# A change to a kernel

A Trainium2 kernel in raw Bass. Each change is traced through the code before it is run; then its result is given, and at the end why.

## The inputs

From the reference program:

~~~python
D_MODEL = 1024
BATCH = 1
SEQ = 1024
DEPTH = 1
MIX_WIDTH = D_MODEL
HEAD_DIM = 64
ATT_WIDTH = MIX_WIDTH // 2
ATT_HEADS = ATT_WIDTH // HEAD_DIM
IDX_HEADS = 4
IDX_DIM = HEAD_DIM
TOPK_MAX = 256
Q_BLOCK = 128
ROPE_THETA = 10000.0
INDEXER_SCALE = (IDX_HEADS ** -0.5) * (IDX_DIM ** -0.5)
SSD_WIDTH = MIX_WIDTH - ATT_WIDTH
SSD_HEAD_DIM = 64
SSD_HEADS = SSD_WIDTH // SSD_HEAD_DIM
SSD_GROUPS = 2
D_STATE = 64
CONV_WIDTH = 4
CONV_CH = SSD_WIDTH + 2 * SSD_GROUPS * D_STATE
CHUNK = 128
N_GROUPS_MOE = 4
EXPERTS_PER_GROUP = 4
N_EXPERTS = N_GROUPS_MOE * EXPERTS_PER_GROUP
TOP_K_IN_GROUP = 2
EXPERT_FF = 256
ALPHA = (2 * DEPTH) ** 0.25
BETA = (8 * DEPTH) ** -0.25
LN_EPS = 1e-5
IN_SPLIT_SIZES = (ATT_WIDTH, HEAD_DIM, HEAD_DIM, IDX_HEADS * IDX_DIM, IDX_DIM, IDX_HEADS, SSD_WIDTH, CONV_CH, SSD_HEADS)
IN_WIDTH = sum(IN_SPLIT_SIZES)
IN_SPLIT_POINTS = tuple(int(v) for v in np.cumsum(IN_SPLIT_SIZES)[:-1])
DEPTH_2 = 2
GRID_W = 64
NA_WIN_H = 8
NA_WIN_W = 16
def setup_inputs(seed=0):
    out = dict(first_inputs(seed))
    for name, value in second_inputs(seed + 1).items():
        if name != "x":
            out[name + "_2"] = value
    return out
def setup_inputs(seed=0):
    import zlib
    import numpy as np
    out = dict(_drawn_inputs(seed))
    spreads = {}
    factors = {'b_route_group': 5.802, 'b_route_expert': 5.144, 'swa_sink_2': 8.0, 'mla_q_norm_2': 2.681}
    for name, (base, spread) in spreads.items():
        noise = np.random.default_rng([zlib.crc32(name.encode()), seed]).standard_normal(out[name].shape)
        drawn = base * np.exp(spread * noise) if base else spread * noise
        out[name] = jnp.asarray(drawn.astype(out[name].dtype))
    for name, factor in factors.items():
        out[name] = (out[name] * factor).astype(out[name].dtype)
    return out
~~~

## The kernel

This version passes the check below. Parts that the changes do not touch are left out, as marked.

~~~python
from contextlib import ExitStack
import numpy as np
import concourse.bass as bass
from concourse import mybir
F32 = mybir.dt.float32
F32R = mybir.dt.float32r
U32 = mybir.dt.uint32
ALU = mybir.AluOpType
ACT = mybir.ActivationFunctionType
AX = mybir.AxisListType
P = 128
S = 1024
D = 1024
T = S // P
KD = D // P
HALF = 512
BANK = 512
HEADS = 8
HD = 64
# ... lines 20 to 25 left out
EXPERTS = 16
# ... lines 27 to 32 left out
ROPE_CHUNKS = 8
XBC_CHUNKS = 6
LAYERS = 2
RMS_EPS = 1e-6
GRID_W = 64
GRID_H = S // GRID_W
NA_HEADS = 4
NA_H = 8
NA_W = 16
# ... lines 42 to 44 left out
MLA_D = 96
SWA_HEADS = 6
CAP = 128
HIDE = -1e30
# ... lines 49 to 53 left out
        self.before = None
# ... lines 55 to 57 left out
        self.book = book
        self.names = names + (("moved",) if meanwhile else ())
        self.meanwhile = meanwhile
    def __enter__(self):
        book = self.book
# ... lines 63 to 67 left out
        block = self.opened.enter_context(nc.Block(no_gpsimd_drain=False))
        old = book.before.sems if book.before else []
        @block.sync
        def _(sp):
            for s in old:
                sp.sem_clear(s)
            for to, what in self.meanwhile:
                sp.dma_start(to, what).then_inc(self.sems[-1], 16)
        self.block = block
# ... lines 77 to 82 left out
            def _(sp):
                sp.wait_ge(self.sems[-1], 16 * len(self.meanwhile))
# ... lines 85 to 87 left out
        self.book.before = self
# ... lines 89 to 96 left out
def tile(t, size=P):
    return slice(t * size, (t + 1) * size)
def spread(ap, shape):
    return ap.unsqueeze(len(shape) - 1).broadcast_to(shape)
def turn(book, ps, ident, rows, turned, width, gain=None, meanwhile=()):
    nc = book.nc
    chunks = width // P
    groups = [(c, h) for c in range(chunks) for h in range(2)]
# ... lines 105 to 138 left out
def root_mean_squares(book, rows, segments, eps, stats, junk, source=None, meanwhile=()):
# ... lines 140 to 148 left out
            def _(sp):
                for n in range(T // 2):
                    sp.dma_start(rows[:, tile(n, 2), :], source[:, tile(n, 2), :]).then_inc(rows_in[n], 16)
# ... lines 152 to 189 left out
        (gain, gain_from), (shift, shift_from) = gain, shift
# ... lines 191 to 214 left out
        def _(pool):
            pool.wait_ge(consts_in, 32)
            for t in by_pool:
                pool.wait_ge(centred, t + 1)
                nc.gpsimd.tensor_tensor(rows[:, t, :], rows[:, t, :], gain[:, :], ALU.mult).then_inc(pool_gained, 1)
                pool.wait_ge(pool_gained, t + 1)
                nc.gpsimd.tensor_tensor(rows[:, t, :], rows[:, t, :], shift[:, :], ALU.add).then_inc(pool_shifted, 1)
        @block.scalar
        def _(act):
            act.wait_ge(moments, 1)
            nc.scalar.activation(root, var, ACT.Sqrt).then_inc(roots, 1)
# ... lines 226 to 236 left out
def turn_split(book, ps, ident, rows, high, low, width, gain=None):
    nc = book.nc
    groups = [(c, h) for c in range(width // P) for h in range(2)]
    with Stage(book, "turned_full", "high_ready", "low_ready") as (block, full, high_ready, low_ready):
        @block.tensor
        def _(pe):
            for g, (c, h) in enumerate(groups):
                if g >= 8:
                    pe.wait_ge(low_ready, g - 7)
                for j in range(4):
                    last = nc.tensor.transpose(ps[:, g % 8, tile(j)], rows[:, 4 * h + j, tile(c)], ident[:, :])
                last.then_inc(full, 1)
# ... lines 249 to 273 left out
def rotate(book, ps, turner, cos, sin, raw, chunks, parts=P):
    nc = book.nc
    order, chunks = chunks, len(chunks)
    with ExitStack() as ctx, Stage(book, "turned_full", "cos_done", "sin_done", "rotated") as (
            block, full, cos_done, sin_done, rotated):
        by_cos = ctx.enter_context(nc.sbuf_tensor(f"by_cos{book.count}", [P, 2, S], F32))
        by_sin = ctx.enter_context(nc.sbuf_tensor(f"by_sin{book.count}", [P, 2, S], F32))
# ... lines 281 to 290 left out
        def _(pool):
            for n in range(chunks):
                if n >= 2:
                    pool.wait_ge(rotated, n - 1)
                nc.gpsimd.tensor_tensor(by_cos[0:parts, n % 2, :], raw[0:parts, order[n], :], cos[0:parts, :],
                                        ALU.mult).then_inc(cos_done, 1)
        @block.vector
        def _(dve):
            for n in range(chunks):
                dve.wait_ge(full, n + 1)
                if n >= 2:
                    dve.wait_ge(rotated, n - 1)
                nc.vector.tensor_tensor(by_sin[0:parts, n % 2, :],
                                        ps[0:parts, 2 * (n % 4):2 * (n % 4) + 2, :].rearrange("p a b -> p (a b)"),
                                        sin[0:parts, :], ALU.mult).then_inc(sin_done, 1)
                dve.wait_ge(cos_done, n + 1)
# ... lines 307 to 313 stand in the diff
    count = [len([1 for m, _ in groups if m == n]) for n in range(N)]
    first = [sum(count[:n]) for n in range(N)]
    by_act = [items[n]["add"] is not None or g % 2 == 0 for g, (n, _) in enumerate(groups)]
    def copied(eng, act_copied, dve_copied, g):
        if by_act[g]:
            eng.wait_ge(act_copied, sum(by_act[:g + 1]))
        else:
# ... lines 321 to 329 stand in the diff
        turned = sb("turned", [P, 4, BANK])
        top = sb("top", [P, 4])
        less = sb("less", [P, 4])
        total = sb("total", [P, 4])
        sunk = sb("sunk", [P, 4])
        over = sb("over", [P, 4])
# ... lines 336 to 341 stand in the diff
                item = items[n]
                if n >= 2:
                    pe.wait_ge(probs_ready, n - 1)
                for h in range((item["keys"] + BANK - 1) // BANK):
# ... lines 346 to 375 left out
        def _(act):
            def exponentials(n):
# ... lines 378 to 384 left out
                source = logits[:, n % 2, 0:item["keys"]] if item["add"] is not None else raw(n)
                nc.scalar.activation(probs[:, n % 2, 0:item["keys"]], source, ACT.Exp, scale=scale,
                                     bias=less[:, s4], accum_out=total[:, s4]).then_inc(probs_ready, 1)
# ... lines 388 to 391 left out
            for n, item in enumerate(items):
                for j in range(count[n]):
                    g = first[n] + j
                    if by_act[g]:
                        act.wait_ge(turned_full, g + 1)
                        if g >= 4:
                            act.wait_ge(values_used, g - 3)
                        w = min(4, item["keys"] // P - 4 * j) * P
                        nc.scalar.activation(turned[:, g % 4, 0:w], ps[:, 4 + g % 2, 0:w],
                                             ACT.Copy).then_inc(act_copied, 1)
                if n + 2 < N:
                    exponentials(n + 2)
        @block.vector
        def _(dve):
            chain = Chain(dve, steps)
# ... lines 407 to 412 stand in the diff
                    dve.wait_ge(sink_done, n - 3)
                m = top[:, n % 4:n % 4 + 1]
                if item["add"] is not None:
                    chain.step(nc.vector.tensor_tensor_reduce(
                        logits[:, n % 2, 0:item["keys"]], raw(n), item["add"], 1.0, -3e38, ALU.add, ALU.max, m))
                else:
                    chain.step(nc.vector.tensor_reduce(m, raw(n), AX.X, ALU.max))
                if item["sink"] is not None:
                    chain.step(nc.vector.tensor_scalar(m, m, scale, item["sink"], ALU.mult, ALU.max))
                nc.vector.tensor_scalar(less[:, n % 4:n % 4 + 1], m, -1.0 if item["sink"] is not None else -scale,
                                        None, ALU.mult).then_inc(logits_ready, 1)
            def write(n):
# ... lines 425 to 431 left out
                dve.wait_ge(values_used, first[n] + count[n])
                nc.vector.tensor_scalar(item["out"], ps[:, 6 + n % 2, 0:HD], over[:, s4], None,
                                        ALU.mult).then_inc(written, 1)
            maxima(0)
            maxima(1)
            for n, item in enumerate(items):
                for j in range(count[n]):
                    g = first[n] + j
                    if not by_act[g]:
                        dve.wait_ge(turned_full, g + 1)
                        if g >= 4:
                            dve.wait_ge(values_used, g - 3)
                        w = min(4, item["keys"] // P - 4 * j) * P
                        nc.vector.tensor_copy(turned[:, g % 4, 0:w], ps[:, 4 + g % 2, 0:w]).then_inc(dve_copied, 1)
# ... lines 446 to 451 stand in the diff
            block, x_in0, x_in1, w_in, w_rows_in, full, read):
        x_in = [x_in0, x_in1]
        wt = ctx.enter_context(nc.sbuf_tensor("wt_index", [P, len(INDEX_CHUNKS), KD, P], F32))
        wr = ctx.enter_context(nc.sbuf_tensor("wr_small", [P, KD, SMALL], F32))
        @block.sync
        def _(sp):
            sp.dma_start(wt[:, :, :, :], A["w_turned_index"]).then_inc(w_in, 16)
            for h in range(2):
                sp.dma_start(xt[:, :, tile(h, HALF)],
                             A["xt"].rearrange("(k p) s -> p k s", p=P)[:, :, tile(h, HALF)]).then_inc(x_in[h], 16)
            sp.dma_start(wr[:, :, :], A["w_rows_small"]).then_inc(w_rows_in, 16)
# ... lines 463 to 495 left out
def choose_keys(book, ps, A, xt, raw, small, xbc, z, masks, moff):
# ... lines 497 to 499 left out
    M = len(chunks)
    pieces = [(0, 3), (3, 7), (7, M)]
    piece_of = [n for n, (a, b) in enumerate(pieces) for _ in range(a, b)]
    groups = [(m, h) for m in range(M) for h in range(2)] + [(None, t) for t in range(T)]
    before = {2: 0, 3: 0}
    for t in range(4, T):
        before[t] = len(groups) * sum(range(3, t)) // sum(range(3, T + 1))
# ... lines 507 to 517 left out
        w_in = [w_in0, w_in1, w_in2]
        sb = lambda name, shape: ctx.enter_context(nc.sbuf_tensor(name, shape, F32))
# ... lines 520 to 527 left out
        def _(sp):
            sp.dma_start(causal[:, :], A["causal"]).then_inc(causal_in, 16)
            for n, (a, b) in enumerate(pieces):
                sp.dma_start(wt[:, a:b], A["w_turned"][:, a:b]).then_inc(w_in[n], 16)
            sp.wait_ge(projected, 8)
            sp.dma_start(wz, A["w_rows_z"]).then_inc(w_z_in, 16)
        @block.gpsimd
        def _(pool):
            nc.gpsimd.memset(xbc[:, :, 0:CONV - 1], 0.0).then_inc(edge_zero, 1)
# ... lines 537 to 622 left out
        bias = ctx.enter_context(nc.sbuf_tensor("conv_bias", [P, XBC_CHUNKS], F32))
        acc = ctx.enter_context(nc.sbuf_tensor("conv_acc", [P, 2, S], F32))
        @block.sync
        def _(sp):
            sp.dma_start(taps[:, :, :], A["conv_w"]).then_inc(taps_in, 16)
            sp.dma_start(bias[:, :], A["conv_b"]).then_inc(taps_in, 16)
# ... lines 629 to 644 left out
        def _(act):
            act.wait_ge(taps_in, 32)
            for m in range(XBC_CHUNKS):
                act.wait_ge(summed, m + 1)
                nc.scalar.activation(mixed[:, m, :], acc[:, m % 2, :], ACT.Silu,
                                     bias=bias[:, m:m + 1]).then_inc(done, 1)
def state_space(book, ps, A, ident, ones, mixed, small, z, ssd):
    nc = book.nc
    H = SSD_HEADS
    G = H // 2
    with ExitStack() as ctx:
        sb = lambda name, shape: ctx.enter_context(nc.sbuf_tensor(name, shape, F32))
# ... lines 657 to 659 left out
        bias = sb("dt_bias", [P, H])
# ... lines 661 to 681 left out
            def _(sp):
                for to, what in ((upto, A["upto"]), (bias, A["dt_bias"].broadcast_to([P, H])),
                                 (a_log, A["a_log"].broadcast_to([P, H])), (skip, A["d_skip"].broadcast_to([P, H])),
                                 (norm_w, A["ssd_norm_w"].broadcast_to([P, BANK]))):
                    sp.dma_start(to[:, :], what).then_inc(consts_in, 16)
                sp.dma_start(hidden[:, :, :], A["hidden"]).then_inc(consts_in, 16)
# ... lines 688 to 761 left out
            pairs = sb("pairs", [P, H, P])
# ... lines 763 to 913 left out
def mix_out(book, ps, weights, high, low, residual_scale, rows, source, after=None):
    nc = book.nc
    units = [(h, slice(4 * q, 4 * q + 4)) for h in range(2) for q in range(2)]
# ... lines 917 to 919 left out
        w_in = [w_in0, w_in1, w_in2, w_in3]
        w = ctx.enter_context(nc.sbuf_tensor(f"w_mix{book.count}", [P, 2, 4, HALF], F32))
        w_high = ctx.enter_context(nc.sbuf_tensor(f"w_high{book.count}", [P, KD, D], F32R))
        w_low = ctx.enter_context(nc.sbuf_tensor(f"w_low{book.count}", [P, KD, D], F32R))
# ... lines 924 to 936 left out
        def _(act):
            for u, (h, ks) in enumerate(units):
                act.wait_ge(w_in[u], 16)
                nc.scalar.activation(w_high[:, ks, tile(h, HALF)], w[:, u % 2, :, :],
                                     ACT.Copy).then_inc(high_ready, 1)
# ... lines 942 to 971 left out
    W = GR + EXPERTS
    with ExitStack() as ctx, Stage(book, "w_in", "bias_in", "full", "shifted", "exps", "dve_steps") as (
            block, w_in, bias_in, full, shifted, exps, steps):
        sb = lambda name, shape: ctx.enter_context(nc.sbuf_tensor(name, shape, F32))
        w = sb("w_route", [P, KD, W])
        bias = sb("b_route", [P, W])
# ... lines 978 to 986 left out
        both = sb("both", [P, T, PER])
# ... lines 988 to 991 left out
        def _(sp):
            sp.dma_start(w[:, :, :], A["w_route"]).then_inc(w_in, 16)
            sp.dma_start(bias[:, :], A["b_route"].broadcast_to([P, W])).then_inc(bias_in, 16)
        @block.tensor
        def _(pe):
            pe.wait_ge(w_in, 16)
            for t in range(T):
                for k in range(KD):
                    last = nc.tensor.matmul(ps[:, t, 0:W], turned[:, k, tile(t)], w[:, k, :], start=(k == 0),
                                            stop=(k == KD - 1))
                last.then_inc(full, 1)
        @block.scalar
        def _(act):
            act.wait_ge(shifted, 1)
            nc.scalar.activation(b[:, :, :], b[:, :, :], ACT.Exp).then_inc(exps, 1)
            act.wait_ge(shifted, 2)
            nc.scalar.activation(second_w, second_w, ACT.Exp).then_inc(exps, 1)
# ... lines 1009 to 1059 left out
        sb = lambda name, shape: ctx.enter_context(nc.sbuf_tensor(name, shape, F32))
# ... lines 1061 to 1064 left out
        both = sb("both_picked", [P, T, E])
        before = sb("before", [P, T, E])
# ... lines 1067 to 1075 left out
        at = sb("at", [P, 2 * T])
# ... lines 1077 to 1081 left out
        slot = sb("slot", [P, 2 * T])
# ... lines 1083 to 1087 left out
        def _(sp):
            for to, what in ((upto, A["upto"]), (count, A["count"]), (eights, A["eights"]), (token, A["token"])):
                sp.dma_start(to[:, :], what).then_inc(consts_in, 16)
# ... lines 1091 to 1158 left out
def experts_one(book, ps, A, ident, block_tokens, block_expert):
    nc = book.nc
    UP, DOWN = 4, 2
    UNITS = UP + DOWN
    with ExitStack() as ctx:
        sb = lambda name, shape, dt=F32: ctx.enter_context(nc.sbuf_tensor(name, shape, dt))
# ... lines 1165 to 1287 left out
def combine_one(book, A, slots, weights, rows):
    nc = book.nc
    with ExitStack() as ctx, Stage(book, "scaled", "added") as (block, scaled, added):
        part = ctx.enter_context(nc.sbuf_tensor("part", [P, 4, D], F32))
        came_in = A["came_in"]
        @block.gpsimd
        def _(pool):
            for n in range(2 * T):
                if n >= 4:
                    pool.wait_ge(added, n - 3)
                pool.indirect_dma_start(part[:, n % 4, :], None, A["expert_out"],
                                        bass.IndirectOffsetOnAxis(ap=slots[:, n % 2, n // 2:n // 2 + 1], axis=0))\
                    .then_inc(came_in[n % 4], 16)
        @block.vector
        def _(dve):
            for t in range(T):
                nc.vector.tensor_scalar(rows[:, t, :], rows[:, t, :], ALPHA, None, ALU.mult).then_inc(scaled, 1)
            dve.wait_ge(scaled, T)
            for n in range(2 * T):
                dve.wait_ge(came_in[n % 4], 16 * (n // 4 + 1))
                if n % 2:
                    dve.wait_ge(added, n)
# ... lines 1310 to 1381 stand in the diff
    with ExitStack() as ctx, Stage(book, "w_in", "full", "read", "shared") as (block, w_in, full, read, shared):
        wq = ctx.enter_context(nc.sbuf_tensor("w_uq", [P, 2, H * MLA_D], F32))
        wkv = ctx.enter_context(nc.sbuf_tensor("w_ukv", [P, 2 * H * HD], F32))
        mine = bass.ds(layer * P, P)
        @block.sync
        def _(sp):
            sp.dma_start(wq[:, :, :], A["mla_w_uq"][mine]).then_inc(w_in, 16)
            sp.dma_start(wkv[:, :], A["mla_w_ukv"][mine]).then_inc(w_in, 16)
        @block.tensor
        def _(pe):
            pe.wait_ge(w_in, 32)
# ... lines 1393 to 1432 left out
        def _(dve):
            for h in range(H):
                nc.vector.tensor_copy(k[HD:MLA_D, h, :], k_rope[HD:MLA_D, :])
# ... lines 1436 to 1441 left out
        sb = lambda name, shape, dt=F32: ctx.enter_context(nc.sbuf_tensor(name, shape, dt))
# ... lines 1443 to 1451 left out
        def _(sp):
            sp.dma_start(w[:, :, :], A["w_router"][bass.ds(layer * P, P)]).then_inc(w_in, 16)
            for what, to in units:
                sp.dma_start(to, what).then_inc(units_in, 16)
            sp.wait_ge(units_in, 16 * len(units))
# ... lines 1457 to 1472 left out
        def _(act):
            act.wait_ge(shifted, 1)
            nc.scalar.activation(aff[:, :, :], aff[:, :, :], ACT.Exp).then_inc(exps, 1)
# ... lines 1476 to 1499 left out
UNITS, UP_UNITS, RAW_UNITS = 12, 8, 4
def expert_unit(A, layer, e, n):
    if n < UP_UNITS:
        h, kind, q = n // 4, (n // 2) % 2, n % 2
        w = (A["w_gate_2"], A["w_up_2"])[kind]
        chunks, cols = slice(4 * q, 4 * q + 4), tile(h, HALF)
    else:
        q = n - UP_UNITS
        w, chunks, cols = A["w_down_2"], slice(2 * q, 2 * q + 2), slice(0, D)
# ... lines 1509 to 1511 left out
def experts_two(book, ps, A, layer, taken_in, summed, ident, gain, gates, index, raw, rows_dram, sum_dram):
    nc = book.nc
    UP, RING, AHEAD = UP_UNITS, 6, 4
    with ExitStack() as ctx:
        sb = lambda name, shape, dt=F32: ctx.enter_context(nc.sbuf_tensor(name, shape, dt))
        w_high = sb("high_ring", [P, RING, 2048], F32R)
        w_low = sb("low_ring", [P, RING, 2048], F32R)
# ... lines 1519 to 1531 left out
        with Stage(book, *unit_sems, "high_ready", "low_ready", "unit_used", "x_turned", "x_high_ready",
                   "x_low_ready", "silu_done", "hid_ready", "hid_turned", "h_high_ready", "h_low_ready",
                   "out_ready", "first_ready", "from_ready", "to_ready", "gate_ready") as (block, *sems):
# ... lines 1535 to 1629 left out
                def split(e, n, later):
                    if later or n >= RAW_UNITS:
                        act.wait_ge(unit_in[n % RAW_UNITS], 16 * (UNITS // RAW_UNITS) * e + 16 * (n // RAW_UNITS))
                    if later or n >= RING:
                        act.wait_ge(unit_used, e * UNITS + n - RING + 1)
                    nc.scalar.activation(w_high[:, n % RING, :], raw[:, n % RAW_UNITS, :], ACT.Copy).then_inc(high_ready, 1)
# ... lines 1636 to 1674 left out
                def split(e, n):
                    dve.wait_ge(high_ready, e * UNITS + n + 1)
                    nc.vector.tensor_tensor(w_low[:, n % RING, :], raw[:, n % RAW_UNITS, :],
                                            w_high[:, n % RING, :].bitcast(F32), ALU.subtract).then_inc(low_ready, 1)
# ... lines 1679 to 1738 left out
    even, odd = slice(0, HD), slice(HD, P)
    with Stage(book, "odd_copied") as (block, odd_copied):
        @block.gpsimd
        def _(pool):
            for whole, other in pairs:
                nc.gpsimd.memset(other[even, :], 0.0)
        @block.vector
        def _(dve):
            for whole, other in pairs:
                nc.vector.tensor_copy(other[odd, :], whole[odd, :]).then_inc(odd_copied, 1)
            for n, (whole, other) in enumerate(pairs):
                dve.wait_ge(odd_copied, n + 1)
                nc.vector.memset(whole[odd, :], 0.0)
def neighbourhood_items(qk, odd_keys, v, bias, bias_mid, out):
    items = []
    for t in range(T):
        first = min(max(t - 2, 0), T - 4)
# ... lines 1756 to 1766 left out
    items = []
# ... lines 1768 to 1782 left out
    items = []
# ... lines 1784 to 1786 left out
        at = (lo - t + 1) * P
# ... lines 1788 to 1798 left out
    sb = lambda ctx, name, shape: ctx.enter_context(nc.sbuf_tensor(name, shape, F32))
# ... lines 1800 to 1803 left out
            raw = sb(choice, "raw", [P, ROPE_CHUNKS, S])
# ... lines 1805 to 1828 left out
        rows = heads_out
# ... lines 1830 to 1835 left out
        gain = sb(mid, "ln_gain", [P, D])
# ... lines 1837 to 1851 left out
def load(book, pairs):
    nc = book.nc
    with Stage(book, "loaded") as (block, loaded):
        @block.sync
        def _(sp):
            for to, what in pairs:
                sp.dma_start(to, what).then_inc(loaded, 16)
            sp.wait_ge(loaded, 16 * len(pairs))
def block_two(book, ps, A, ident, stats):
    nc = book.nc
    sb = lambda ctx, name, shape, dt=F32: ctx.enter_context(nc.sbuf_tensor(name, shape, dt))
# ... lines 1863 to 1870 left out
def layer_two(book, ps, A, layer, taken_in, summed, ident, stats, sb):
    nc = book.nc
    with ExitStack() as whole:
        mine = bass.ds(layer * P, P)
        gain_f = sb(whole, "gain_f", [P, KD])
        gates = sb(whole, "slot_gates", [P, EXPERTS])
        index = sb(whole, "slot_index", [P, EXPERTS], U32)
        mix = sb(whole, "mix", [P, T, D])
        raw = mix[:, :, :].rearrange("p (n a) d -> p n (a d)", a=2)
# ... lines 1880 to 1953 stand in the diff
                v_mla = sb(part, "v_mla", [P, T, MLA_HEADS * HD])
                with ExitStack() as inner:
                    latents = sb(inner, "latents", [P, 3, S])
                    gain = sb(inner, "gain_l", [P, 3])
                    junk = sb(inner, "junk_l", [P, 2, 256])
                    lat = feats[:, :, 256:640]
                    root_mean_squares(book, lat, [(0, 256), (256, 384)], RMS_EPS, stats, junk,
                                      meanwhile=[(gain[:, :], A["latent_gain"][mine])])
                    turn(book, ps, ident, lat, latents, 384, gain)
                    expand_latents(book, ps, A, layer, latents, qk[:, 9, :], q, k, v_mla)
                    turner96 = sb(inner, "turner96b", [P, P])
                    cos96 = sb(inner, "cos96b", [P, S])
                    sin96 = sb(inner, "sin96b", [P, S])
# ... lines 1967 to 1969 left out
        with ExitStack() as part:
            gain = sb(part, "gain_g", [P, KD])
            junk = sb(part, "junk_g", [P, 2, D])
            root_mean_squares(book, mix, [(0, 256), (256, 640), (640, 1024)], RMS_EPS, stats, junk,
                              meanwhile=[(gain[:, :], A["group_norm"][mine]), (gain_f[:, :], A["ffn_norm"][mine])])
            with ExitStack() as split:
                high = sb(split, "mix_high2", [P, KD, S], F32R)
                low = sb(split, "mix_low2", [P, KD, S], F32R)
# ... lines 1978 to 1986 left out
def finish_two(book, A, stats, sb):
    nc = book.nc
    with ExitStack() as ctx:
        rows = sb(ctx, "final_rows", [P, T, D])
        gain = sb(ctx, "final_gain", [P, D])
        junk = sb(ctx, "junk_f", [P, 2, D])
        root_mean_squares(book, rows, [(0, D)], RMS_EPS, stats, junk, source=A["residual_rows"],
                          meanwhile=[(gain[:, :], A["final_norm"].broadcast_to([P, D]))])
        with Stage(book, "scaled", "stored") as (block, scaled, stored):
            @block.vector
            def _(dve):
                for t in range(T):
                    nc.vector.tensor_tensor(rows[:, t, :], rows[:, t, :], gain[:, :], ALU.mult).then_inc(scaled, 1)
            @block.sync
            def _(sp):
                for t in range(T):
                    sp.wait_ge(scaled, t + 1)
                    sp.dma_start(A["out"][tile(t), :], rows[:, t, :]).then_inc(stored, 16)
                sp.wait_ge(stored, 16 * T)
def program(nc, A):
    with ExitStack() as ctx:
        ps = ctx.enter_context(nc.psum_tensor("ps", [P, 8, BANK], F32))
        ident = ctx.enter_context(nc.sbuf_tensor("ident", [P, P], F32))
        ones = ctx.enter_context(nc.sbuf_tensor("ones", [P, P], F32))
        stats = ctx.enter_context(nc.sbuf_tensor("stats", [P, 2, 3 * T], F32))
        book = Book(nc)
# ... lines 2013 to 2037 left out
        cos = np.concatenate([np.ones((before, S), f), c, c, np.ones((after, S), f)])
        sin = np.concatenate([np.zeros((before, S), f), s, s, np.zeros((after, S), f)])
        turner = np.zeros((before + dim + after,) * 2, f)
# ... lines 2041 to 2044 left out
    cos, sin, turner = rope(HD, 0, 0)
# ... lines 2046 to 2049 left out
    first = np.clip(c - NA_W // 2, 0, GRID_W - NA_W)
    inside = (c[None, :] >= first[:, None]) & (c[None, :] < first[:, None] + NA_W)
    outside = np.where(inside, f(0), f(HIDE)).astype(f)
    out["na_outside"] = np.tile(outside, (2, 2 * NA_H - 1))
# ... lines 2054 to 2064 left out
    for m, cols in enumerate(columns):
        cols = np.asarray(cols)
# ... lines 2067 to 2075 left out
    A = constants()
# ... lines 2077 to 2080 left out
    cols = [r(128 * m, 128 * m + 128) for m in range(4)] + [r(640, 768), r(768, 896)]
# ... lines 2082 to 2090 left out
        A[n] = i[n]
# ... lines 2092 to 2098 left out
    cols = [r(128 * m, 128 * m + 128) for m in range(4)] + [r(1184 + 128 * m, 1312 + 128 * m) for m in range(3)]
    cols += [np.concatenate([r(1568 + 64 * g, 1632 + 64 * g)] * 2) for g in range(2)]
    cols += [np.concatenate([np.full(64, -1), r(1152, 1184), np.full(32, -1)])]
    rows = np.concatenate([r(512, 768), r(768, 1024), r(1024, 1152), r(1696, 1824)])
# ... lines 2103 to 2125 left out
    A = {n: nc.dram_tensor("in_" + n, a.shape, mybir.dt.from_np(a.dtype), kind="ExternalInput").ap()
         for n, a in arrays.items()}
# ... lines 2128 to 2131 left out
~~~

## The check

Each version is built for the chip and then run in the instruction-level simulator with its race detector on. The run must end, and the outputs must be finite and agree with the reference within bounds. A version can fail by a data race, a semaphore race, a deadlock, NaN or inf, wrong values, a read of memory that it has not written, or a refusal by the build. The simulator fills memory that was never written with NaN and refuses most reads of bytes that still belong to an earlier tile. The race detector takes semaphore waits and drains, with what follows from them, as order. Queue order serves between TensorE's matmuls and transposes, except in the row-tile case below; on another engine it does not order a compute instruction's write after an earlier compute instruction's read, whatever the distance. It also counts as data races, when nothing orders them, two engines on one PSUM bank and 32-partition quadrant, reads included; two matmuls from different row tiles of one tiling mode into one bank and quadrant; and two Pool instructions in which different Q7 cores both read or both write the same 16 partitions, the cores being counted from each operand's start partition. A wait on an engine's compute instruction covers its earlier compute instructions. Most reads of SBUF or PSUM bytes last written under another tensor's name are refused, padding included.

## Change 1, to the kernel above

~~~diff
--- before.py
+++ after.py
@@ -307,7 +307,7 @@
                 dve.wait_ge(sin_done, n + 1)
                 nc.vector.tensor_tensor(raw[0:parts, order[n], :], by_cos[0:parts, n % 2, :], by_sin[0:parts, n % 2, :],
                                         ALU.add).then_inc(rotated, 1)
-def attend(book, ps, ident, items, scale, widest):
+def attend(book, ps, ident, items, scale, widest, tables=None):
     nc = book.nc
     N = len(items)
     groups = [(n, j) for n, item in enumerate(items) for j in range((item["keys"] // P + 3) // 4)]
@@ -321,9 +321,11 @@
             eng.wait_ge(dve_copied, g + 1 - sum(by_act[:g + 1]))
     with ExitStack() as ctx, Stage(
             book, "scores_full", "logits_ready", "probs_ready", "turned_full", "act_copied", "dve_copied",
-            "values_used", "dve_steps", "sink_done", "written") as (
+            "values_used", "dve_steps", "sink_done", "written", "loaded", "summed_up") as (
             block, scores_full, logits_ready, probs_ready, turned_full, act_copied, dve_copied,
-            values_used, steps, sink_done, written):
+            values_used, steps, sink_done, written, loaded, summed_up):
+        transfers, sums, needed = tables if tables else ((), (), N)
+        sums_from = needed - 2 - 3 * len(sums)
         sb = lambda name, shape: ctx.enter_context(nc.sbuf_tensor(f"{name}{book.count}", shape, F32))
         logits = sb("logits", [P, 2, widest])
         probs = sb("probs", [P, 2, widest])
@@ -336,6 +338,11 @@
         def raw(n):
             flat = ps[:, 2 * (n % 2):2 * (n % 2) + 2, :].rearrange("p a b -> p (a b)")
             return flat[:, 0:items[n]["keys"]]
+        if transfers:
+            @block.sync
+            def _(sp):
+                for to, what in transfers:
+                    sp.dma_start(to, what).then_inc(loaded, 16)
         @block.tensor
         def _(pe):
             def score(n):
@@ -407,6 +414,8 @@
             def maxima(n):
                 item = items[n]
                 dve.wait_ge(scores_full, n + 1)
+                if sums and n == needed:
+                    dve.wait_ge(summed_up, len(sums))
                 if n >= 2:
                     dve.wait_ge(probs_ready, n - 1)
                 if item["sink"] is not None and n >= 4:
@@ -446,6 +455,15 @@
                 if n + 2 < N:
                     maxima(n + 2)
                 write(n)
+                i = (n - sums_from) // 3
+                if sums and (n - sums_from) % 3 == 0 and 0 <= i < len(sums):
+                    out, table, more = sums[i]
+                    if i:
+                        dve.wait_ge(summed_up, i)
+                    else:
+                        dve.wait_ge(loaded, 16 * len(transfers))
+                    nc.vector.scalar_tensor_tensor(out=out, in0=table, scalar=HD ** 0.5, in1=more, op0=ALU.mult,
+                                                   op1=ALU.add).then_inc(summed_up, 1)
 def project_index(book, ps, A, xt, raw, small):
     nc = book.nc
     with ExitStack() as ctx, Stage(book, "x_in0", "x_in1", "w_in", "w_rows_in", "full", "read") as (
@@ -1310,72 +1328,175 @@
                 out = rows[:, n // 2, :]
                 nc.vector.scalar_tensor_tensor(out=out, in0=part[:, n % 4, :], scalar=weights[:, n % 2, n // 2:n // 2 + 1],
                                                in1=out, op0=ALU.mult, op1=ALU.add).then_inc(added, 1)
-def project_two(book, ps, A, layer, high, low, qk, rows_out):
-    nc = book.nc
-    TURNED, UNITS = 5, 8
+def project_two(book, ps, A, layer, high, low, qk, odd_keys, rows_out, scratch, band, sink):
+    nc = book.nc
+    SLOTS, BANKS = 3, 6
     W = 2 * P
-    with ExitStack() as ctx, Stage(book, "w_in", "high_ready", "low_ready", "full", "read") as (
-            block, w_in, high_ready, low_ready, full, read):
-        w = ctx.enter_context(nc.sbuf_tensor("w_unit", [P, KD * W], F32))
-        w_high = ctx.enter_context(nc.sbuf_tensor("w_unit_high", [P, 2, KD * W], F32R))
-        w_low = ctx.enter_context(nc.sbuf_tensor("w_unit_low", [P, 2, KD * W], F32R))
-        mine = bass.ds(layer * P, P)
-        groups = [(u, m, h) for u in range(TURNED) for m in range(2) for h in range(2)]
-        groups += [(u, None, t) for u in range(TURNED, UNITS) for t in range(T)]
-        def piece(ap, slot, m, k):
-            if m is None:
-                return ap[:, slot, k * W:(k + 1) * W]
-            return ap[:, slot, (m * KD + k) * P:(m * KD + k + 1) * P]
+    UNIT = KD * P
+    rotated_chunks = (4, 5, 6, 7, 8, 9)
+    units = [("chunk", m) for m in rotated_chunks]
+    units += [("rows", 0), ("chunk", 0), ("rows", 1), ("chunk", 1), ("rows", 2), ("chunk", 2), ("chunk", 3)]
+    loads = [(u, q) for u, (kind, _) in enumerate(units) for q in range(2 if kind == "rows" else 1)]
+    loads_to = [sum(1 for v, _ in loads if v <= u) for u in range(len(units))]
+    groups = [(u, part) for u, (kind, _) in enumerate(units) for part in range(T if kind == "rows" else 2)]
+    groups_to = [sum(1 for v, _ in groups if v <= u) for u in range(len(units))]
+    group_of = {(units[u][1], part): g for g, (u, part) in enumerate(groups) if units[u][0] == "chunk"}
+    keys_of = {2: 0, 3: 1, 7: 2, 8: 3}
+    even, odd = slice(0, HD), slice(HD, P)
+    cos, sin = (scratch[:, 0, :], scratch[:, 2, :]), (scratch[:, 1, :], scratch[:, 3, :])
+    by_cos = scratch[:, 4, :].rearrange("p (a b) -> p a b", a=2)
+    by_sin = scratch[:, 5, :].rearrange("p (a b) -> p a b", a=2)
+    raw = scratch[:, 6:8, :]
+    mine = bass.ds(layer * P, P)
+    with ExitStack() as ctx, Stage(book, "w_in0", "w_in1", "tables_in", "high_ready", "low_ready", "full", "read",
+                                   "turned_full", "cos_done", "sin_done", "rotated") as (
+            block, w_in0, w_in1, tables_in, high_ready, low_ready, full, read, turned_full, cos_done, sin_done,
+            rotated):
+        w_in = [w_in0, w_in1]
+        w_high = ctx.enter_context(nc.sbuf_tensor("w_unit_high", [P, SLOTS, UNIT], F32R))
+        w_low = ctx.enter_context(nc.sbuf_tensor("w_unit_low", [P, SLOTS, UNIT], F32R))
+        turner = ctx.enter_context(nc.sbuf_tensor("turners", [P, 2, P], F32))
+        TABLES = 8
+        def pattern(r):
+            return (1, MLA_D) if rotated_chunks[r] == 9 else (0, P)
         @block.sync
         def _(sp):
-            for u in range(UNITS):
-                if u < TURNED:
-                    what = A["w_turned_2"][mine, 2 * u:2 * u + 2].rearrange("p m k c -> p (m k c)")
-                    to = w[:, :]
+            def load(j):
+                u, q = loads[j]
+                kind, m = units[u]
+                if kind == "chunk":
+                    what = A["w_turned_2"][mine, m:m + 1].rearrange("p m k c -> p (m k c)")
+                    to = raw[:, j % 2, :]
                 else:
-                    what = A["w_rows_2"][mine][:, :, tile(u - TURNED, W)]
-                    to = w[:, :].rearrange("p (k w) -> p k w", w=W)
-                if u >= 1:
-                    sp.wait_ge(low_ready, u)
-                sp.dma_start(to, what).then_inc(w_in, 16)
+                    what = A["w_rows_2"][mine][:, 4 * q:4 * q + 4, tile(m, W)]
+                    to = raw[:, j % 2, :].rearrange("p (k w) -> p k w", w=W)
+                sp.dma_start(to, what).then_inc(w_in[j % 2], 16)
+            load(0)
+            load(1)
+            for to, what in ((turner[:, 0, :], A["turner64"]), (cos[0], A["cos64"]), (sin[0], A["sin64"]),
+                             (turner[:, 1, :], A["turner96"]), (cos[1], A["cos96"]),
+                             (sin[1], A["sin96"]), (band[:, :], A["swa_band"]),
+                             (sink[:, :], A["swa_sink"][bass.ds(layer, 1)].broadcast_to([P, SWA_HEADS]))):
+                sp.dma_start(to, what).then_inc(tables_in, 16)
+            for j in range(2, len(loads)):
+                sp.wait_ge(low_ready, j - 1)
+                load(j)
+            sp.wait_ge(tables_in, 16 * TABLES)
         @block.tensor
         def _(pe):
-            for g, (u, m, part) in enumerate(groups):
-                pe.wait_ge(low_ready, u + 1)
-                if g >= 8:
-                    pe.wait_ge(read, g - 7)
-                if m is None:
-                    pairs = [(high[:, k, tile(part)], low[:, k, tile(part)],
-                              piece(w_high, u % 2, m, k), piece(w_low, u % 2, m, k)) for k in range(KD)]
-                    out = ps[:, g % 8, 0:W]
+            def turn_chunk(r):
+                which, parts = pattern(r)
+                m = rotated_chunks[r]
+                pe.wait_ge(tables_in, 16 * TABLES)
+                for h in range(2):
+                    if r >= 1:
+                        pe.wait_ge(sin_done, 2 * (r - 1) + h + 1)
+                    pe.wait_ge(read, group_of[m, h] + 1)
+                    nc.tensor.matmul(ps[0:parts, BANKS + h, :], turner[0:parts, which, 0:parts],
+                                     qk[0:parts, m, tile(h, HALF)], start=True, stop=True).then_inc(turned_full, 1)
+            pending = None
+            for g, (u, part) in enumerate(groups):
+                kind, m = units[u]
+                pe.wait_ge(low_ready, loads_to[u])
+                if g >= BANKS:
+                    pe.wait_ge(read, g - BANKS + 1)
+                first = loads_to[u] - (2 if kind == "rows" else 1)
+                if kind == "rows":
+                    piece = lambda ap, k: ap[:, (first + k // 4) % SLOTS, (k % 4) * W:(k % 4 + 1) * W]
+                    pairs = [(high[:, k, tile(part)], low[:, k, tile(part)], piece(w_high, k), piece(w_low, k))
+                             for k in range(KD)]
+                    out = ps[:, g % BANKS, 0:W]
                 else:
-                    pairs = [(piece(w_high, u % 2, m, k), piece(w_low, u % 2, m, k),
-                              high[:, k, tile(part, HALF)], low[:, k, tile(part, HALF)]) for k in range(KD)]
-                    out = ps[:, g % 8, :]
+                    piece = lambda ap, k: ap[:, first % SLOTS, tile(k)]
+                    pairs = [(piece(w_high, k), piece(w_low, k), high[:, k, tile(part, HALF)],
+                              low[:, k, tile(part, HALF)]) for k in range(KD)]
+                    out = ps[:, g % BANKS, :]
                 split_products(nc, out, pairs).then_inc(full, 1)
+                if part == 0 and pending is not None:
+                    turn_chunk(pending)
+                    pending = None
+                if part == 1 and kind == "chunk" and m in rotated_chunks:
+                    pending = rotated_chunks.index(m)
         @block.scalar
         def _(act):
             def split(u):
-                act.wait_ge(w_in, 16 * (u + 1))
-                nc.scalar.activation(w_high[:, u % 2, :], w[:, :], ACT.Copy).then_inc(high_ready, 1)
+                for j in range(loads_to[u - 1] if u else 0, loads_to[u]):
+                    act.wait_ge(w_in[j % 2], 16 * (j // 2 + 1))
+                    if u >= 2:
+                        act.wait_ge(full, groups_to[u - 2])
+                    nc.scalar.activation(w_high[:, j % SLOTS, :], raw[:, j % 2, :], ACT.Copy).then_inc(high_ready, 1)
             split(0)
-            for g, (u, m, part) in enumerate(groups):
-                if (g == 0 or groups[g - 1][0] != u) and u + 1 < UNITS:
+            for g, (u, part) in enumerate(groups):
+                kind, m = units[u]
+                if part == 0 and u + 1 < len(units):
                     split(u + 1)
                 act.wait_ge(full, g + 1)
-                if m is None:
-                    out, made = rows_out[:, part, tile(u - TURNED, W)], ps[:, g % 8, 0:W]
+                if kind == "rows":
+                    nc.scalar.activation(rows_out[:, part, tile(m, W)], ps[:, g % BANKS, 0:W], ACT.Copy)\
+                        .then_inc(read, 1)
+                elif m in (2, 3):
+                    cols = tile(part, HALF)
+                    nc.scalar.activation(qk[even, m, cols], ps[even, g % BANKS, :], ACT.Copy)
+                    nc.scalar.activation(odd_keys[odd, keys_of[m], cols], ps[odd, g % BANKS, :], ACT.Copy)\
+                        .then_inc(read, 1)
                 else:
-                    out, made = qk[:, 2 * u + m, tile(part, HALF)], ps[:, g % 8, :]
-                nc.scalar.activation(out, made, ACT.Copy).then_inc(read, 1)
+                    nc.scalar.activation(qk[:, m, tile(part, HALF)], ps[:, g % BANKS, :], ACT.Copy).then_inc(read, 1)
+        @block.gpsimd
+        def _(pool):
+            nc.gpsimd.memset(odd_keys[even, :, :], 0.0)
+            nc.gpsimd.memset(qk[odd, 2:4, :], 0.0)
+            pool.wait_ge(tables_in, 16 * TABLES)
+            for n in range(2 * len(rotated_chunks)):
+                r, h = divmod(n, 2)
+                which, parts = pattern(r)
+                m = rotated_chunks[r]
+                cols = tile(h, HALF)
+                pool.wait_ge(read, group_of[m, h] + 1)
+                if n >= 2:
+                    pool.wait_ge(rotated, n - 1)
+                nc.gpsimd.tensor_tensor(by_cos[0:parts, n % 2, :], qk[0:parts, m, cols], cos[which][0:parts, cols],
+                                        ALU.mult).then_inc(cos_done, 1)
+            for m in (7, 8):
+                r = rotated_chunks.index(m)
+                pool.wait_ge(cos_done, 2 * r + 2)
+                pool.wait_ge(turned_full, 2 * r + 2)
+                nc.gpsimd.memset(qk[odd, m, :], 0.0)
         @block.vector
         def _(dve):
-            for u in range(UNITS):
-                if u >= 2:
-                    dve.wait_ge(full, len([g for g in groups if g[0] <= u - 2]))
-                dve.wait_ge(high_ready, u + 1)
-                nc.vector.tensor_tensor(w_low[:, u % 2, :], w[:, :],
-                                        w_high[:, u % 2, :].bitcast(F32), ALU.subtract).then_inc(low_ready, 1)
+            def split(u):
+                for j in range(loads_to[u - 1] if u else 0, loads_to[u]):
+                    if u >= 2:
+                        dve.wait_ge(full, groups_to[u - 2])
+                    dve.wait_ge(high_ready, j + 1)
+                    nc.vector.tensor_tensor(w_low[:, j % SLOTS, :], raw[:, j % 2, :],
+                                            w_high[:, j % SLOTS, :].bitcast(F32), ALU.subtract).then_inc(low_ready, 1)
+            def rotate_chunk(r):
+                which, parts = pattern(r)
+                m = rotated_chunks[r]
+                for h in range(2):
+                    n = 2 * r + h
+                    cols = tile(h, HALF)
+                    dve.wait_ge(turned_full, n + 1)
+                    if n >= 2:
+                        dve.wait_ge(rotated, n - 1)
+                    nc.vector.tensor_tensor(by_sin[0:parts, n % 2, :], ps[0:parts, BANKS + h, :],
+                                            sin[which][0:parts, cols], ALU.mult).then_inc(sin_done, 1)
+                    dve.wait_ge(cos_done, n + 1)
+                    dve.wait_ge(sin_done, n + 1)
+                    if m in keys_of:
+                        nc.vector.tensor_tensor(qk[even, m, cols], by_cos[even, n % 2, :], by_sin[even, n % 2, :],
+                                                ALU.add)
+                        nc.vector.tensor_tensor(odd_keys[odd, keys_of[m], cols], by_cos[odd, n % 2, :],
+                                                by_sin[odd, n % 2, :], ALU.add).then_inc(rotated, 1)
+                    else:
+                        nc.vector.tensor_tensor(qk[0:parts, m, cols], by_cos[0:parts, n % 2, :],
+                                                by_sin[0:parts, n % 2, :], ALU.add).then_inc(rotated, 1)
+            split(0)
+            for u, (kind, m) in enumerate(units):
+                if u + 1 < len(units):
+                    split(u + 1)
+                if u >= 1 and units[u - 1][0] == "chunk" and units[u - 1][1] in rotated_chunks:
+                    rotate_chunk(rotated_chunks.index(units[u - 1][1]))
 def expand_latents(book, ps, A, layer, latents, k_rope, q, k, v):
     nc = book.nc
     H = MLA_HEADS
@@ -1880,74 +2001,35 @@
         with ExitStack() as attention:
             qk = sb(attention, "qk", [P, 10, S])
             feats = sb(attention, "feats", [P, T, 768])
-            with ExitStack() as part:
-                high = sb(part, "xn_high", [P, KD, S], F32R)
-                low = sb(part, "xn_low", [P, KD, S], F32R)
-                gain = sb(part, "gain_a", [P, KD])
-                with ExitStack() as squares:
-                    junk = sb(squares, "junk_a", [P, 2, D])
-                    root_mean_squares(book, mix, [(0, D)], RMS_EPS, stats, junk, source=A["residual_rows"],
-                                      meanwhile=[(gain[:, :], A["attn_norm"][mine])])
-                turn_split(book, ps, ident, mix, high, low, D, gain)
-                project_two(book, ps, A, layer, high, low, qk, feats)
-            with ExitStack() as part:
-                turner = sb(part, "turner64", [P, P])
-                cos = sb(part, "cos64", [P, S])
-                sin = sb(part, "sin64", [P, S])
-                turner96 = sb(part, "turner96a", [P, P])
-                cos96 = sb(part, "cos96", [P, S])
-                sin96 = sb(part, "sin96", [P, S])
-                load(book, [(turner[:, :], A["turner64"]), (cos[:, :], A["cos64"]), (sin[:, :], A["sin64"]),
-                            (turner96[:, :], A["turner96"]), (cos96[:, :], A["cos96"]), (sin96[:, :], A["sin96"])])
-                rotate(book, ps, turner, cos, sin, qk, range(4, 9))
-                rotate(book, ps, turner96, cos96, sin96, qk, [9], MLA_D)
-            with ExitStack() as part:
-                bias = sb(part, "na_bias", [P, NA_HEADS, (2 * NA_H - 1) * GRID_W])
-                bias_mid = sb(part, "na_bias_mid", [P, NA_HEADS, 5 * P])
-                outside = sb(part, "outside", [P, (2 * NA_H - 1) * GRID_W])
-                outside_mid = sb(part, "outside_mid", [P, 5 * P])
-                band = sb(part, "band", [P, 3 * P])
-                sink = sb(part, "sink", [P, SWA_HEADS])
-                odd_keys = sb(part, "odd_keys", [P, 4, S])
-                v = feats[:, :, 0:256]
-                with Stage(book, "loaded", "odd_copied", "mid_ready") as (block, loaded, odd_copied, mid_ready):
-                    @block.sync
-                    def _(sp):
-                        table = A["na_rpb"][bass.ds(layer * GRID_W, GRID_W)]
-                        sp.dma_start(bias[0:GRID_W, :, :], table).then_inc(loaded, 16)
-                        sp.dma_start(bias[GRID_W:P, :, GRID_W:], table[:, :, 0:(2 * NA_H - 2) * GRID_W])\
-                            .then_inc(loaded, 16)
-                        sp.dma_start(outside[:, :], A["na_outside"]).then_inc(loaded, 16)
-                        sp.dma_start(outside_mid[:, :], A["na_outside_mid"]).then_inc(loaded, 16)
-                        sp.dma_start(band[:, :], A["swa_band"]).then_inc(loaded, 16)
-                        sp.dma_start(sink[:, :], A["swa_sink"][bass.ds(layer, 1)].broadcast_to([P, SWA_HEADS]))\
-                            .then_inc(loaded, 16)
-                        sp.wait_ge(loaded, 16 * 6)
-                    @block.gpsimd
-                    def _(pool):
-                        nc.gpsimd.memset(odd_keys[0:HD, :, :], 0.0)
-                    @block.vector
-                    def _(dve):
-                        odd = slice(HD, P)
-                        for n, c in enumerate((2, 3, 7, 8)):
-                            nc.vector.tensor_copy(odd_keys[odd, n, :], qk[odd, c, :]).then_inc(odd_copied, 1)
-                        for n, c in enumerate((2, 3, 7, 8)):
-                            dve.wait_ge(odd_copied, n + 1)
-                            nc.vector.memset(qk[odd, c, :], 0.0)
-                        dve.wait_ge(loaded, 16 * 6)
-                        first = (NA_H // 2 - 1) * GRID_W
-                        for h in range(NA_HEADS):
-                            nc.vector.scalar_tensor_tensor(out=bias_mid[:, h, :], in0=bias[:, h, first:first + 5 * P],
-                                                           scalar=HD ** 0.5, in1=outside_mid[:, :], op0=ALU.mult,
-                                                           op1=ALU.add).then_inc(mid_ready, 1)
-                        for h in range(NA_HEADS):
-                            dve.wait_ge(mid_ready, h + 1)
-                            nc.vector.scalar_tensor_tensor(out=bias[:, h, GRID_W:], in0=bias[:, h, GRID_W:],
-                                                           scalar=HD ** 0.5, in1=outside[:, GRID_W:], op0=ALU.mult,
-                                                           op1=ALU.add)
-                attend(book, ps, ident, neighbourhood_items(qk, odd_keys, v, bias, bias_mid, mix), HD ** -0.5, 5 * P)
-                attend(book, ps, ident, window_items(qk, odd_keys, feats[:, :, 640:768], band, sink, mix),
-                       HD ** -0.5, 3 * P)
+            with ExitStack() as near:
+                odd_keys = sb(near, "odd_keys", [P, 4, S])
+                band = sb(near, "band", [P, 3 * P])
+                sink = sb(near, "sink", [P, SWA_HEADS])
+                with ExitStack() as part:
+                    high = sb(part, "xn_high", [P, KD, S], F32R)
+                    low = sb(part, "xn_low", [P, KD, S], F32R)
+                    gain = sb(part, "gain_a", [P, KD])
+                    with ExitStack() as squares:
+                        junk = sb(squares, "junk_a", [P, 2, D])
+                        root_mean_squares(book, mix, [(0, D)], RMS_EPS, stats, junk, source=A["residual_rows"],
+                                          meanwhile=[(gain[:, :], A["attn_norm"][mine])])
+                    turn_split(book, ps, ident, mix, high, low, D, gain)
+                    project_two(book, ps, A, layer, high, low, qk, odd_keys, feats, mix, band, sink)
+                bias = sb(near, "na_bias", [P, NA_HEADS, (2 * NA_H - 1) * GRID_W])
+                bias_mid = sb(near, "na_bias_mid", [P, NA_HEADS, 5 * P])
+                outside = sb(near, "outside", [P, (2 * NA_H - 1) * GRID_W])
+                outside_mid = sb(near, "outside_mid", [P, 5 * P])
+                table = A["na_rpb"][bass.ds(layer * GRID_W, GRID_W)]
+                transfers = [(bias[0:GRID_W, :, :], table),
+                             (bias[GRID_W:P, :, GRID_W:], table[:, :, 0:(2 * NA_H - 2) * GRID_W]),
+                             (outside[:, :], A["na_outside"]), (outside_mid[:, :], A["na_outside_mid"])]
+                first = (NA_H // 2 - 1) * GRID_W
+                sums = [(bias_mid[:, h, :], bias[:, h, first:first + 5 * P], outside_mid[:, :])
+                        for h in range(NA_HEADS)]
+                sums += [(bias[:, h, GRID_W:], bias[:, h, GRID_W:], outside[:, GRID_W:]) for h in range(NA_HEADS)]
+                window = window_items(qk, odd_keys, feats[:, :, 640:768], band, sink, mix)
+                near_items = neighbourhood_items(qk, odd_keys, feats[:, :, 0:256], bias, bias_mid, mix)
+                attend(book, ps, ident, window + near_items, HD ** -0.5, 5 * P, (transfers, sums, len(window)))
             with ExitStack() as part:
                 q = sb(part, "q_mla", [P, MLA_HEADS, S])
                 k = qk[:, 0:MLA_HEADS, :]
~~~

### Trace

1. Hunks in order.
- `attend` gains `tables`, semaphores `loaded` and `summed_up`, and `sums_from = needed - 2 - 3 * len(sums)`.
- `attend`, SP: four table DMAs on `loaded`.
- `maxima`: waits `summed_up >= len(sums)` at `n == needed`.
- DVE item loop: one bias sum every third item.
- `project_two` rewritten: 13 units and 16 loads into `raw = scratch[:, 6:8]`, rings `w_high`/`w_low` of 3 slots of 1024, banks 0-5 for groups and 6-7 for turns, and the rotation fused in. `cos`/`sin` lie in `mix` rows 0-3, `by_cos`/`by_sin` in rows 4-5. It also writes `odd_keys`, `band` and `sink`.
- `layer_two`: `odd_keys`, `band` and `sink` now live beside `high`/`low`. The rotate and bias stages are gone, and one `attend` runs window items, then neighbourhood items.

2. Numbers. Units: 0-5 chunks 4..9, 6 rows0, 7 chunk0, 8 rows1, 9 chunk1, 10 rows2, 11 chunk2, 12 chunk3.
- `loads_to` = 1,2,3,4,5,6,8,9,11,12,14,15,16.
- `groups_to` = 2,4,6,8,10,12,20,22,30,32,40,42,44.
- Slots `j % 3`: u5 has 2; u6 has 0,1; u7 has 2; u8 has 0,1; u9 has 2; u10 has 0,1; u11 has 2; u12 has 0.

3. Does a split overwrite a slot still read by TensorE? `split(u)` waits `full >= groups_to[u - 2]`.
- u3 takes slot 0 from u0 and waits for u1's groups.
- u6 takes slots 0,1 from u3, u4 and waits for 10, the end of u4.
- u7 takes slot 2 from u5 and waits for 12. u8 follows u6 and waits for 20.
- u12 takes slot 0 from u10 and waits for 40.

Neighbouring units never share a slot. The old DVE read of `w_high` slot j-3 is covered too, since those `full` counts follow `pe.wait_ge(low_ready, loads_to[u])`. The rows piece `(first + k // 4) % SLOTS` matches load q, which holds k 4q..4q+3 at 256 columns each.

4. `raw` reuse and DMA counts. `load(j)` waits `low_ready >= j - 1`, so the DVE read of load j-2 is done, and that read followed `high_ready`. ACT waits `w_in[j % 2] >= 16 * (j // 2 + 1)`, with one DMA in flight per semaphore. For u6, ACT waits on j=7, whose load needs `low_ready >= 6` (j=5, split u5). That split depends on nothing later, so no cycle forms. `tables_in` has 8 DMAs, equal to `TABLES`, and every wait is at the full 128. DVE reads `sin` behind `turned_full`, which follows PE's wait on `tables_in`.

5. Deadlock in the rotation? DVE order is split0, split1, split2, rot0, split3, rot1, and so on. PE issues turn r after group (u=r+1, part 0).
- Turn 0 needs `read >= 1` and `read >= 2`. ACT issues split(2) before evacuating group 2, after groups 0 and 1, so both arrive.
- Turn 1 needs `sin_done >= 1, 2` from rot0. That needs split2 (`full >= 2`), turn 0 and Pool's `cos_done`, all earlier.
- Turn 5 sits after group 12. rot5 comes at u=6, after split(7), which needs `full >= 12` and load 8.

Every wait points backwards.

6. Banks and rotation buffers. Bank `g % 6` is reused behind `read >= g - 5`. For m in (2,3) both ACT copies precede the increment, which covers the earlier one. Bank `6 + h` is rewritten behind `sin_done >= 2(r-1)+h+1`, the DVE read of that bank. `by_cos` and `by_sin` slot `n % 2` wait `rotated >= n - 1`. The DVE write to `qk[.., m, cols]` follows `turned_full` and `cos_done` at n+1, which are PE's and Pool's reads of those columns. For chunks 7 and 8 the memset of `qk[odd, m, :]` waits `cos_done` and `turned_full` at `2r + 2`, and DVE writes only the even half there. Chunk 9 leaves partitions 96-127 as projected, as before.

7. Pool neighbours. The check counts two Pool instructions in which different Q7 cores both write the same 16 partitions, with cores counted from each operand's start partition.
- `memset(odd_keys[even, :, :])` starts at 0, so cores 0-3 write partitions 0-63.
- `memset(qk[odd, 2:4, :])` starts at 64, so cores 0-3 write partitions 64-127. These two are disjoint.
- The first `tensor_tensor(by_cos[0:128, 0, :], ...)` starts at 0, so cores 4-7 write partitions 64-127.

The second memset carries no `then_inc`. The waits between it and the `by_cos` write are on `tables_in` (DMA) and `read` (ACT), and neither follows from the memset. The Trainium skill, GPSIMD Engine Reference, states that consecutive Pool instructions are no barrier between cores and says to put a wait on the producer's completion between them. Partitions 64-79 are therefore written by core 0 and by core 4 with nothing between. The bytes differ, `qk` against `mix`, but the rule as worded names partitions. Whether it also needs common bytes is open, and the Trainium skill does not say. The removed stage had a single Pool memset, with the odd-half memsets on DVE. The final memsets are safe on this count: `cos_done >= 2r + 2` is met, but the last `by_cos` writes (n = 10, 11, partitions 0-95) are not awaited, since the waits stop at 8 and 10. That corrects "safe": `memset(qk[odd, 7, :])` on cores 0-3 meets the n = 11 write of partitions 64-95 on cores 4-5 unordered, in the same form.

8. Space per partition during `project_two`, in bytes:
- `mix` 32768, `qk` 40960, `feats` 24576, `odd_keys` 16384
- `band` 1536, `sink` 24, `high` + `low` 65536
- rings 24576, `turners` 1024
- `ident` 512, `ones` 512, `stats` 192
- gains, gates and index 192

The sum is 208792, against about 212992 usable after the 16 KiB scratch in the Trainium skill, SBUF — State Buffer. The margin is about 4,000 before padding. The allocations of `block_two`, if any, are left out.

9. `attend` sums. There are 8 sums. `window_items` is left out; 6 heads by 8 tiles gives `needed` = 48 and `sums_from` = 22, with sums at n = 22, 25, ..., 43. `maxima(48)` is issued at n = 46 and its wait for 8 is met. The in-place sum 4+h waits `summed_up >= 4 + h`, covering the `bias_mid` reads. `first` = 192, so columns 192..831 avoid the unwritten `bias[64:, :, 0:64]`. `loaded` is waited at the full 64. Window items have sinks and come first, so the `sink_done >= n - 3` counts are unchanged. The `sink_done` increments are left out.

10. First writers. `qk[odd, 2:4]` comes from the memset, `qk[even, 2:4]` from ACT. `odd_keys` odd halves come from ACT (0, 1) and DVE (2, 3), and even halves from the memset. `mix` scratch keeps its name and is rewritten by the heads in later stages. All reads have writers.

11. Weighing. Slots, banks, semaphore counts and values close. Two points stay open. The first is the Pool pairs of step 7, where instructions starting at partition 64 and at partition 0 put different cores on the same partitions with no completion wait. This holds on every schedule if the rule goes by partitions as worded. The second is the thin SBUF margin, which the printed lines leave inside the limit. The forecast is a data race on Pool in `project_two`; the version passes if the rule needs common bytes.

Verdict before the run: it fails with a data race (chance of passing: 48 in 100).

### Result

The version failed with a data race.

~~~text
RaceCondition: Serialization hazard (Pool instruction with Q7 core 0 writing SBUF partitions 64-79 then Pool instruction with Q7 core 4 writing SBUF partitions 64-79): the earlier instruction is Pool instruction #133 and engine Pool is only synchronized with Pool instructions through #131 when the current instruction issues; two Q7 cores both reading, or both writing, the same 16 SBUF partitions at the same time can corrupt data and hang the Pool engine (seen on trn2 hardware). Make the Pool engine wait for the earlier instruction's completion before it issues the current one.
Earlier instruction:
I-8623 :  PL Memset out=[dt.float32@qk_set+657408:[[10240, 64], [1, 2048]]] mode=Const constant=0 
Current instruction:
I-8626 :  PL TensorTensor wait:S[read_25]>=1 out=[dt.float32@mix_set+4096:[[8192, 128], [1, 512]]] in=[dt.float32@qk_set+4096:[[10240, 128], [1, 512]], dt.float32@mix_set:[[8192, 128], [1, 512]]] op=AluOpType.mult  update:S[cos_done_25]++1
~~~

## Trying a fix

Step 7 found it: #133 is `memset(qk[odd, 2:4, :])`, #135-side core 4 belongs to the first `by_cos` write, sharing partitions 64-79. A repair must supply a completion wait between them, and `cos_done` at 12 before the closing memsets, its second pair.

~~~diff
--- before.py
+++ after.py
@@ -1350,7 +1350,7 @@
     mine = bass.ds(layer * P, P)
     with ExitStack() as ctx, Stage(book, "w_in0", "w_in1", "tables_in", "high_ready", "low_ready", "full", "read",
-                                   "turned_full", "cos_done", "sin_done", "rotated") as (
+                                   "turned_full", "cos_done", "sin_done", "rotated", "cleared") as (
             block, w_in0, w_in1, tables_in, high_ready, low_ready, full, read, turned_full, cos_done, sin_done,
-            rotated):
+            rotated, cleared):
         w_in = [w_in0, w_in1]
         w_high = ctx.enter_context(nc.sbuf_tensor("w_unit_high", [P, SLOTS, UNIT], F32R))
@@ -1445,5 +1445,6 @@
         def _(pool):
             nc.gpsimd.memset(odd_keys[even, :, :], 0.0)
-            nc.gpsimd.memset(qk[odd, 2:4, :], 0.0)
+            nc.gpsimd.memset(qk[odd, 2:4, :], 0.0).then_inc(cleared, 1)
+            pool.wait_ge(cleared, 1)
             pool.wait_ge(tables_in, 16 * TABLES)
             for n in range(2 * len(rotated_chunks)):
@@ -1459,5 +1460,5 @@
             for m in (7, 8):
                 r = rotated_chunks.index(m)
-                pool.wait_ge(cos_done, 2 * r + 2)
+                pool.wait_ge(cos_done, 2 * len(rotated_chunks))
                 pool.wait_ge(turned_full, 2 * r + 2)
                 nc.gpsimd.memset(qk[odd, m, :], 0.0)
~~~

The `cleared` wait orders the opening memsets before every `by_cos` write. At the end `cos_done >= 12` covers n = 10 and 11 and implies the old 8 and 10. Neither wait can close a cycle, since Pool's own earlier instructions supply both counts. The new cost is one semaphore and no SBUF. The remaining risk is a later fault that this one hid, in the rotation or in the merged `attend`, whose left-out lines cannot be traced. Chance of passing: 82 in 100.

The patched version passed the check.

The run confirms the patched version in the simulator, not on a chip; the closing wait was not tested alone. The patch cures the fault: `cleared` gives the memsets' completion, and `cos_done >= 12` the last multiplies'. It gives up the overlap of those memsets with Pool's multiplies. The odd-half memsets could instead go to DVE, as in the removed stage; that was not run, but it makes "A repair must supply a completion wait" too strict. "#135-side" is wrong: the message calls the later instruction I-8626 and numbers only #131 and #133.

## Why change 1 failed

The rule comes from the message: two Q7 cores must not both write, or both read, the same 16 partitions unordered. The bytes need not overlap. Before the change the odd halves were cleared on DVE, the stage's one Pool memset started at partition 0, and Pool's multiplies, which started there too, ran in other stages. The message says a trn2 chip can corrupt data and hang.

The trace in hindsight. Step 7 decided it and named the reported pair.

One sentence of step 7 is false: "The final memsets are safe on this count". The step withdrew it, and its list of n = 10, 11 is right. The m = 7 memset waits only for `cos_done >= 8`, but Pool's earlier wait for `rotated >= 10` at n = 11 follows DVE's wait for `cos_done >= 10`, so the writes n = 8 and 9 are covered and only n = 10 and 11 are left unawaited. The run that failed did not report this pair.

The message settles the doubt of steps 7 and 11: common bytes are not required. The build settles step 8: the allocations fit. Step 9 guessed `needed` = 48 and the sink counts from left-out lines; the patched version leaves `attend` as the change made it, and it passes.

To carry over. When a change puts Pool instructions whose operands start at different partitions on one queue, such as a memset from partition 64 beside an operation from partition 0, count the cores from each operand's start and see whether different cores both write, or both read, the same 16 partitions, even in different tensors. If so, look for a Pool wait on the earlier instruction's completion, or on something that follows from it.
